# A change to a kernel

A Trainium2 kernel in raw Bass. Each change is traced through the code before it is run; then its result is given, and at the end why.

## The inputs

From the reference program:

~~~python
D_MODEL = 1024
BATCH = 1
SEQ = 128
DEPTH = 1
DEC_BATCH = 1
DEC_SEQ = 2048
PAST_LEN = 128
GRID_W = 64
N_DIR = 2
D_MIX = D_MODEL
NORM_EPS = 1e-6
D_LRU = D_MIX // 4
LRU_BLOCKS = 4
LRU_BW = D_LRU // LRU_BLOCKS
CONV_W = 4
LRU_C = 8.0
D_RW = 3 * D_MIX // 8
RW_HD = 64
RW_HEADS = D_RW // RW_HD
RW_R_W = 64
RW_R_A = 64
RW_R_G = 128
RW_GN_EPS = 64e-5
D_GLA = D_MIX - D_LRU - D_RW
GLA_HEADS = 4
GLA_DV = D_GLA // GLA_HEADS
GLA_DK = GLA_DV // 2
D_GLA_K = GLA_HEADS * GLA_DK
GLA_R = 16
GLA_TAU = 16.0
GLA_CHUNK = 64
RW_COLS = 3 * D_RW + 2 * RW_R_W + 2 * RW_R_A + RW_R_G
GLA_COLS = 2 * D_GLA_K + 2 * D_GLA + N_DIR * GLA_R
N_IN = 2 * D_LRU + RW_COLS + GLA_COLS
N_EXPERTS = 16
D_EXPERT = 1024
EC_FACTOR = 2
kernel_name = 'hybrid_lru_rwkv7_gla_ec_moe_diffusion_step'
~~~

The reference program's inputs, by name, type and shape:

~~~text
x_prompt: float32 [1, 128, 1024]
x_sample: float32 [1, 2048, 1024]
c: float32 [1, 1024]
state_lru: float32 [1, 1, 2, 256]
state_rwkv: float32 [1, 1, 2, 6, 64, 64]
state_gla: float32 [1, 1, 2, 4, 48, 96]
c_ctx: float32 [1024]
norm1_g: float32 [1, 1024]
norm2_g: float32 [1, 1024]
w_ada: float32 [1, 1024, 6144]
b_ada: float32 [1, 6144]
w_in: float32 [1, 1024, 3232]
lru_conv_w: float32 [1, 4, 256]
lru_conv_b: float32 [1, 256]
lru_wa: float32 [1, 2, 4, 64, 64]
lru_ba: float32 [1, 2, 256]
lru_wx: float32 [1, 2, 4, 64, 64]
lru_bx: float32 [1, 2, 256]
lru_lambda: float32 [1, 2, 256]
rw_mu: float32 [1, 2, 1536]
rw_w0: float32 [1, 2, 384]
rw_w2: float32 [1, 2, 64, 384]
rw_a0: float32 [1, 2, 384]
rw_a2: float32 [1, 2, 64, 384]
rw_g2: float32 [1, 128, 384]
rw_kk: float32 [1, 384]
rw_ka: float32 [1, 384]
rw_rk: float32 [1, 2, 6, 64]
rw_ln_w: float32 [1, 384]
rw_ln_b: float32 [1, 384]
gla_wg2: float32 [1, 2, 16, 192]
gla_bg: float32 [1, 2, 192]
gla_norm_w: float32 [1, 4, 96]
w_out: float32 [1, 1024, 1024]
w_router: float32 [1, 1024, 16]
w_gate: float32 [1, 16, 1024, 1024]
w_up: float32 [1, 16, 1024, 1024]
w_down: float32 [1, 16, 1024, 1024]
final_norm_g: float32 [1024]
~~~

## The kernel

This version passes the check below. Parts that the changes do not touch are left out, as marked.

~~~python
from contextlib import ExitStack
import numpy as np
import concourse.bass as bass
from concourse import mybir
F32 = mybir.dt.float32
F32R = mybir.dt.float32r
U32 = mybir.dt.uint32
ALU = mybir.AluOpType
ACT = mybir.ActivationFunctionType
AX = mybir.AxisListType
P = 128
D = 1024
KD = D // P
T_CTX, T_LAT = 128, 2048
T = T_CTX + T_LAT
# ... lines 16 to 30 left out
N_IN = GLA0 + 2 * D_GLA_K + 2 * D_GLA + 2 * GLA_R
# ... lines 32 to 36 left out
N_EXP, D_EXP = 16, 1024
CAP_LAT, CAP_CTX = 2 * T_LAT // N_EXP, 2 * T_CTX // N_EXP
EPS = 1e-6
# ... lines 40 to 50 left out
    def sb(self, name, shape, dt=F32):
        return self.stack.enter_context(self.nc.sbuf_tensor(f"{self.name}_{name}", shape, dt))
    def ps(self, name, shape=(P, BANK)):
        return self.stack.enter_context(self.nc.psum_tensor(f"{self.name}_{name}", list(shape), F32))
    def sem(self, name):
        self.sems[name] = self.nc.alloc_semaphore(name=f"{self.name}_{name}")
        return self.sems[name]
    def sem2(self, name):
        return [self.sem(f"{name}_{u}") for u in range(2)]
    def block(self):
        return self.nc.Block()
# ... lines 62 to 64 left out
        self.ident, self.g_row = st.sb("ident", [P, P]), st.sb("g", [P, D])
# ... lines 66 to 69 left out
        self.x_in = st.sem2("x_in")
# ... lines 71 to 74 left out
def stage_modulation(nc, parts, c, c_ctx, w_ada, b_ada):
    NB, RING = MOD_FIRST // BANK, 4
    assert MOD_FIRST == 2 * D and NB == 4
    with Stage(nc, "mod") as st:
# ... lines 79 to 91 left out
        with st.block() as block:
            @block.sync
            def _(sp):
                sp.dma_start(cvec[:, 0, :], c_ctx.rearrange("(p k) -> p k", k=KD)).then_inc(cvec_in, 16)
                sp.dma_start(cvec[:, 1, :], c[0].rearrange("(p k) -> p k", k=KD)).then_inc(cvec_in, 16)
                for n in range(2 * NB):
                    if n >= RING:
                        sp.wait_ge(half_done, n - RING + 1)
                    sp.dma_start(w[n % RING][:, :, :], wv[:, n % 2 * (KD // 2):(n % 2 + 1) * (KD // 2), cols(n // 2)]).then_inc(w_in[n % RING], 16)
                    if n == 0:
                        for v in range(2):
                            sp.dma_start(out[v:v + 1, :], b_ada[:, 0:MOD_FIRST]).then_inc(bias_in, 16)
                        sp.dma_start(parts.ident[:, :], parts.sources[3]).then_inc(parts.ident_in, 16)
                sp.dma_start(parts.g_row[:, :], parts.sources[2].to_broadcast([P, D])).then_inc(parts.g_in, 16)
                parts.load_x(sp, 0)
                parts.load_x(sp, 1)
            @block.scalar
            def _(act):
                act.wait_ge(cvec_in, 32)
                act.activation(sil[:, :, :], cvec[:, :, :].rearrange("p v k -> p k v"), ACT.Silu).then_inc(silu_done, 1)
                for b in range(2):
                    for v in range(2):
                        act.wait_ge(spread_mm, 2 * b + v + 1)
                        act.copy(parts.shift_row[:, v, row_cols(b)], spread[v][:, :]).then_inc(parts.shift_done, 1)
# ... lines 116 to 141 left out
            def _(dve):
# ... lines 143 to 145 left out
                def scaled(b):
# ... lines 147 to 170 left out
    for at in range(2 * first):
# ... lines 172 to 176 left out
    for at in range(2 * last, tiles + behind):
# ... lines 178 to 180 left out
def load_modulated_norm(sp, st_sem, rows, mods, norm_g, scale_col, shift_col):
    g_row, scale_row, shift_row = rows
# ... lines 183 to 188 left out
        hT = [st.sb(f"hT{n}", [P, KD, T], F32R) for n in ("hi", "lo")]
# ... lines 190 to 194 left out
def project_norm(nc, parts, w_in, hT, vt):
    TILES = T // P
    with Stage(nc, "norm") as st:
        ident, scale_row, shift_row, x, x_in = parts.ident, parts.scale_row, parts.shift_row, parts.x, parts.x_in
        h = [st.sb(f"h{u}", [P, D]) for u in range(2)]
        ss = [st.sb(f"ss{u}", [P, 4]) for u in range(2)]
        w_raw = st.sb("w_raw", [P, KD, P])
        wv = [st.sb(f"wv{n}", [P, KD, D_GLA], F32R) for n in ("hi", "lo")]
# ... lines 203 to 206 left out
        sumsq, meansq, root, rstd, normed, h_ready, turned, high, low, v_mm, v_out, v_stored = (st.sem2(n) for n in (
# ... lines 208 to 218 left out
        with st.block() as block:
# ... lines 220 to 237 left out
            def _(pool):
                def store(u, n, tile, seg):
                    pool.wait_ge(v_out[u], n)
                    for half in range(2):
                        pool.dma_start(grid_rows(vt, tile, seg, half), v[u][64 * half:64 * half + 64, :]).then_inc(v_stored[u], 16)
                tiles(store)
                for u in range(2):
                    pool.wait_ge(v_stored[u], 32 * (9 - u))
            @block.scalar
            def _(act):
# ... lines 248 to 250 left out
                def norm(u, n, tile, seg):
                    act.wait_ge(x_in[u], 16 * n)
                    if n > 1:
                        act.wait_ge(turned[u], n - 1)
                    act.activation(h[u][:, :], x[u][:, :], ACT.Square, accum_out=ss[u][:, 0:1]).then_inc(sumsq[u], 1)
                    act.wait_ge(meansq[u], n)
                    act.activation(ss[u][:, 2:3], ss[u][:, 1:2], ACT.Sqrt).then_inc(root[u], 1)
                    if tile < D_GLA // P:
                        split(tile)
# ... lines 260 to 271 left out
            def _(dve):
                def norm(u, n, tile, seg):
                    dve.wait_ge(sumsq[u], n)
                    dve.tensor_scalar(ss[u][:, 1:2], ss[u][:, 0:1], 1.0 / D, EPS, ALU.mult, ALU.add).then_inc(meansq[u], 1)
                    dve.wait_ge(root[u], n)
                    dve.reciprocal(ss[u][:, 3:4], ss[u][:, 2:3]).then_inc(rstd[u], 1)
                    dve.wait_ge(rstd[u], n)
                    dve.wait_ge(parts.scale_done, 4)
                    dve.scalar_tensor_tensor(h[u][:, :], x[u][:, :], ss[u][:, 3:4], scale_row[:, seg, :], ALU.mult, ALU.mult).then_inc(normed[u], 1)
                    dve.wait_ge(normed[u], n)
                    dve.wait_ge(parts.shift_done, 4)
                    dve.tensor_tensor(h[u][:, :], h[u][:, :], shift_row[:, seg, :], ALU.add).then_inc(h_ready[u], 1)
                    if tile < D_GLA // P:
                        cols = slice(tile * P, (tile + 1) * P)
                        dve.wait_ge(w_high, tile + 1)
                        dve.tensor_tensor(wv[1][:, :, cols], w_raw[:, :, :], wv[0][:, :, cols], ALU.subtract).then_inc(w_low, 1)
# ... lines 288 to 323 left out
    parts = []
# ... lines 325 to 341 left out
def project_and_prepare(nc, a, hT, mods, proj, lact, mixT, rec, v_rows, decay, gate, bonus, vt, grec):
# ... lines 343 to 371 left out
    with Stage(nc, "mix") as st:
        raw = st.sb("raw", [P, KD, P])
# ... lines 374 to 505 left out
        def halo(b):
            t0, tn = MIX_BLOCKS[b]
            lo, hi = max(0, t0 - 1), min(T, t0 + tn + 1)
# ... lines 509 to 526 left out
        with st.block() as block:
            @block.sync
            def _(sp):
# ... lines 530 to 584 left out
                def load_lru(q):
# ... lines 586 to 599 left out
                    lo, hi = max(0, t0 - 2), min(T, t0 + tn + 1)
# ... lines 601 to 615 left out
                def load_lora(l):
# ... lines 617 to 625 left out
                    lo, hi, here = halo(b)
# ... lines 627 to 640 left out
                def load_rw(m, js):
# ... lines 642 to 647 left out
                    lo, hi, here = halo(b)
# ... lines 649 to 807 left out
            def _(pool):
                def store(n):
                    c0, width = MIX_COLS[n // NB]
                    t0, tn = MIX_BLOCKS[n % NB]
                    pool.wait_ge(evacuated, n + 1)
                    pool.dma_start(proj[c0:c0 + width, t0:t0 + tn], out[n % OUTS][0:width, 0:tn]).then_inc(out_stored[n % OUTS], 16)
# ... lines 814 to 1169 left out
            def _(dve):
# ... lines 1171 to 1217 left out
                def convolve(q):
# ... lines 1219 to 1235 left out
                    for s, n in SEGS:
                        for w in (0, 1, 3):
                            o = w - 2
                            lo, hi = max(s, s - o, t0), min(s + n, s + n - o, t0 + tn)
# ... lines 1240 to 1462 left out
    parts = [np.concatenate([m, m], 0) for d in range(2) for m in [j.T for j in joins(d)] + [np.eye(C)]]
# ... lines 1464 to 1466 left out
def stage_scans(nc, parts, rec, decay, v_rows, consts_d, state_in, new_state, o, grec, vt, gla_consts_d, gla_state_in, gla_new_state, gla_o):
# ... lines 1468 to 1477 left out
    with Stage(nc, "scn") as st:
# ... lines 1479 to 1488 left out
        Ti, Ui = ([[st.sb(f"{x}{g}{u}", [P, UN, C]) for g in range(G)] for u in range(2)] for x in ("T", "U"))
# ... lines 1490 to 1552 left out
        with st.block() as block:
            @block.sync
            def _(sp):
# ... lines 1556 to 1558 left out
                def load(c):
                    u, at = c % NB, reached(c)
                    for g in range(G):
                        js, rows = slice(UN * g, UN * (g + 1)), slice(at[g] * C, at[g] * C + C)
                        chunk_rec = rec[g, :, at[g]:at[g] + 1, :, :]
                        sp.dma_start(plain[u][:, js, :].rearrange("p j w -> p (j w)"), chunk_rec.rearrange("p c j w -> p (c j w)")).then_inc(rec_in[u], 16)
                        for j in range(GN):
                            sp.dma_start(grc[u][:, g, j, :].rearrange("p (f t) -> p f t", t=C), grec[j, :, :, rows]).then_inc(grec_in[u], 16)
                        sp.dma_start(SV[u][HIGH, g, :, :, :].rearrange("t j h v -> t (j h v)"), v_rows[rows, :]).then_inc(rec_in[u], 16)
                        for h in range(2):
                            sp.dma_start(Vc[u][HALVES[h], g, :, :], v_rows[rows, :].rearrange("t (j h v) -> h t j v", h=2, j=UN)[h]).then_inc(rec_in[u], 16)
                            sp.dma_start(gv[u][HALVES[h], g, :, :], vt[rows, :].rearrange("t (j h x) -> h t j x", h=2, j=GN)[h]).then_inc(grec_in[u], 16)
                def store(c):
                    u, at = c % 2, reached(c)
                    for g in range(G):
                        rows = gla_o[g, at[g] * C:at[g] * C + C, :]
                        sp.wait_ge(con_in, 48)
                        sp.wait_ge(go_done[g], c + 1)
                        for h in range(2):
                            sp.dma_start(rows.rearrange("t (j h x) -> h t j x", h=2, j=GN)[h], gOs[g][u][HALVES[h], :, :]).then_inc(go_out[g][u], 16)
                    for g in range(G):
                        rows = o[g, at[g] * C:at[g] * C + C, :]
                        sp.wait_ge(con_in, 48)
                        sp.wait_ge(o_done[g], c + 1)
                        for h in range(2):
                            sp.dma_start(rows.rearrange("t (j h v) -> h t j v", h=2, j=UN)[h], Os[g][u][HALVES[h], :, :]).then_inc(o_out[g][u], 16)
# ... lines 1585 to 1944 left out
            def _(dve):
# ... lines 1946 to 1966 left out
                def turned(c, l):
# ... lines 1968 to 2064 left out
class MixParts:
# ... lines 2066 to 2070 left out
        self.g_row, self.scale_row, self.shift_row = st.sb("g", [P, D]), st.sb("scale", [P, 2, D]), st.sb("shift", [P, 2, D])
# ... lines 2072 to 2080 left out
        ln_w, ln_b, norm_w, _, _, _, w_router, ident_d = self.sources
# ... lines 2082 to 2088 left out
    def load_rows(self, sp):
        mods, norm2_g = self.sources[4:6]
# ... lines 2091 to 2100 left out
def stage_mix_out(nc, parts, rw_o, bonus, gate, gla_o, proj, x_prompt, x_sample, mixT, y, h2, probs_lat, probs_ctx):
# ... lines 2102 to 2107 left out
    TILES = T // P
    LAST = 7
    assert D_GLA == D_RW and LRU_K + 2 * UN == KD
    with Stage(nc, "out") as st:
        ident, rw_par, gl_par, wr, w_raw = parts.ident, parts.rw_par, parts.gl_par, parts.wr, parts.w_raw
        g_row, scale_row, shift_row, res_row = parts.g_row, parts.scale_row, parts.shift_row, parts.res_row
# ... lines 2114 to 2117 left out
        wo = [st.sb(f"wo{n}", [P, KD, D], F32R) for n in ("hi", "lo")]
        x, y1, h = ([st.sb(f"{n}{u}", [P, D]) for u in range(2)] for n in ("x", "y1", "h"))
        m_raw = [st.sb(f"m_raw{u}", [P, KD, P]) for u in range(2)]
        m = [[st.sb(f"m{n}{u}", [P, KD, P], F32R) for n in ("hi", "lo")] for u in range(2)]
        hT = [st.sb(f"hT{u}", [P, KD, P]) for u in range(2)]
        ss = [st.sb(f"ss{u}", [P, 8]) for u in range(2)]
# ... lines 2124 to 2129 left out
        rw_in, gl_in, gates_in, gl_gate_in, lru_in, x_in, y_out, h_out = (st.sem2(n) for n in (
# ... lines 2131 to 2157 left out
        with st.block() as block:
# ... lines 2159 to 2280 left out
            def _(act):
# ... lines 2282 to 2295 left out
                def square(t, u):
                    act.wait_ge(res_done, t + 1)
                    if t >= 2:
                        act.wait_ge(h_out[u], 16 * (t // 2))
                        act.wait_ge(turned, 2 * (t - 1))
                    act.activation(h[u][:, :], y1[u][:, :], ACT.Square, accum_out=ss[u][:, 0:1]).then_inc(sumsq, 1)
# ... lines 2302 to 2314 left out
                def roots(t, u):
                    act.wait_ge(rw_var, 2 * (t + 1))
                    act.activation(rw_stat[u][:, 2, :], rw_stat[u][:, 1, :], ACT.Sqrt).then_inc(rw_root, 1)
                    act.wait_ge(gl_var, 2 * (t + 1))
                    act.activation(gl_stat[u][:, 2, :], gl_stat[u][:, 1, :], ACT.Sqrt).then_inc(gl_root, 1)
# ... lines 2320 to 2345 left out
            def _(dve):
# ... lines 2347 to 2389 left out
                def norm(t, u):
                    dve.wait_ge(rows_ready, 2)
                    dve.wait_ge(root, t + 1)
                    dve.reciprocal(ss[u][:, 3:4], ss[u][:, 2:3]).then_inc(rstd, 1)
                    dve.wait_ge(rstd, t + 1)
                    dve.scalar_tensor_tensor(h[u][:, :], y1[u][:, :], ss[u][:, 3:4], scale_row[:, min(t, 1), :], ALU.mult, ALU.mult).then_inc(normed, 1)
                    dve.wait_ge(normed, t + 1)
                    dve.tensor_tensor(h[u][:, :], h[u][:, :], shift_row[:, min(t, 1), :], ALU.add).then_inc(h_ready, 1)
# ... lines 2398 to 2420 left out
                def heads_normed(t, u):
# ... lines 2422 to 2429 left out
                    dve.tensor_tensor(gl_heads(gl_of[u][:, :]), gl_heads(gl_of[u][:, :]), gs[:, 3, :].unsqueeze(2).to_broadcast([P, GLA_HEADS, GLA_DV]), ALU.mult).then_inc(gl_normed, 1)
# ... lines 2431 to 2433 left out
                def top_logit(t, u):
                    dve.wait_ge(logits, t + 1)
                    dve.reduce_max(ss[u][:, 4:5], ps_l[:, 0:N_EXP], AX.X).then_inc(top, 1)
                    dve.wait_ge(top, t + 1)
                    dve.tensor_scalar(ss[u][:, 5:6], ss[u][:, 4:5], -1.0, None, ALU.mult).then_inc(ntop, 1)
                def softmax(t, u):
                    dve.wait_ge(expd, t + 1)
                    dve.reciprocal(ss[u][:, 7:8], ss[u][:, 6:7]).then_inc(inv, 1)
                    dve.wait_ge(inv, t + 1)
                    dve.tensor_scalar(pe_exp[u][:, :], pe_exp[u][:, :], ss[u][:, 7:8], None, ALU.mult).then_inc(probs, 1)
                def keep_probs(t, u):
                    dve.wait_ge(prob_mm, t + 1)
                    dve.tensor_copy(pT[:, rows(t)], ps_p[0:N_EXP, 0:P]).then_inc(prob_out, 1)
# ... lines 2447 to 2450 left out
class Parts:
    BLOCKS = [(0, P), (P, P), (CAP_LAT, CAP_CTX)]
# ... lines 2453 to 2455 left out
    RAW, RING, EARLY = 3, 4, 3
    def __init__(self, st, w_gate, w_up, w_down):
# ... lines 2458 to 2460 left out
        self.rows, self.gates = st.sb("rows_all", [P, 3, N_EXP], U32), st.sb("ctx_gates", [P, N_EXP])
        self.sel = st.sb("sel", [P, N_EXP, 2, 2], U32)
        self.raw = [st.sb(f"raw{b}", [P, KD, self.PW]) for b in range(self.RAW)]
        self.w = [[st.sb(f"w{n}{b}", [P, KD, self.PW], F32R) for n in ("hi", "lo")] for b in range(self.RING)]
        self.raw_in = [st.sem(f"raw_in{b}") for b in range(self.RAW)]
        self.hi_done, self.lo_done, self.used = ([st.sem(f"{n}{b}") for b in range(self.RING)] for n in ("hi_done", "lo_done", "used"))
        self.sel_in = st.sem2("sel_in")
# ... lines 2468 to 2473 left out
def stage_route(nc, parts, probs_lat, probs_ctx, con_d, ident_d, sorted_d, picked, c, c_ctx, w_ada, b_ada, mods):
# ... lines 2475 to 2477 left out
    with Stage(nc, "rte") as st:
        ident, gT, rT, blocks = parts.ident, parts.gates, parts.rows, parts.BLOCKS
# ... lines 2480 to 2485 left out
        at = st.sb("at", [N_EXP, CAP_LAT + CAP_CTX])
# ... lines 2487 to 2503 left out
        with st.block() as block:
            @block.sync
            def _(sp):
# ... lines 2507 to 2512 left out
                sp.dma_start(res[:, :], b_ada[:, MOD_LAST:6 * D].to_broadcast([2, D])).then_inc(res_in, 16)
# ... lines 2514 to 2516 left out
                for k in range(parts.EARLY):
                    sp.dma_start(parts.raw[k][:, :, :], parts.source(0, k)).then_inc(parts.raw_in[k], 16)
# ... lines 2519 to 2523 left out
                sp.dma_start(picked.rearrange("(p t) x -> p (t x)", t=RUN), pair[:, :, :].rearrange("p t x -> p (t x)")).then_inc(picked_out, 16)
                sp.wait_ge(biased, 2)
                sp.dma_start(mods[:, MOD_LAST:6 * D], res[:, :]).then_inc(res_stored, 16)
                sp.wait_ge(res_stored, 16)
            @block.gpsimd
            def _(pool):
                pool.wait_ge(out_done, 6)
                pool.wait_ge(picked_out, 16)
                for e in range(2):
                    pick(pool, parts, picked, e)
            @block.scalar
            def _(act):
                act.wait_ge(cvec_in, 32)
                act.activation(sil[:, :, :], cvec[:, :, :].rearrange("p v k -> p k v"), ACT.Silu).then_inc(silu_done, 1)
                for k in range(parts.EARLY):
                    act.wait_ge(parts.raw_in[k], 16)
                    act.copy(parts.w[k][0][:, :, :], parts.raw[k][:, :, :]).then_inc(parts.hi_done[k], 1)
            @block.vector
            def _(dve):
# ... lines 2543 to 2561 left out
                def merge():
# ... lines 2563 to 2569 left out
                    for lists in (4, 2, 1):
                        dst = half[u][:, 0:lists, :]
                        dve.tensor_tensor(dst, src[:, 0:2 * lists:2, :], src[:, 1:2 * lists:2, ::-1], ALU.max).then_inc(merged, 1)
# ... lines 2573 to 2585 left out
                def places():
# ... lines 2587 to 2601 left out
                    step(dve.scalar_tensor_tensor(skip[:, :], begin[:, :], float(RUN), end[:, :], ALU.add, ALU.subtract))
                    dve.wait_ge(con_in, 32)
                    slots = order[0:N_EXP, :]
                    dve.tensor_scalar(step_at[:, RUNS - 1, :], slots, first_at[0:N_EXP, :], None, ALU.add).then_inc(counted, 1)
# ... lines 2606 to 2628 left out
                dve.tensor_copy(gT[0:CAP_CTX, :], ps_g[0:CAP_CTX, 0:N_EXP]).then_inc(out_done, 1)
                dve.wait_ge(turned_r, 1)
                for b, (s0, n) in enumerate(blocks):
                    dve.tensor_copy(rT[0:n, b, :], ps_r[0:n, b * N_EXP:(b + 1) * N_EXP]).then_inc(out_done, 1)
            @block.tensor
            def _(pe):
                pe.wait_ge(silu_done, 1)
                for u in range(2):
                    pe.wait_ge(w_in[u], 16)
                    for k in range(KD):
                        mm = pe.matmul(ps_m[u][0:2, :], sil[:, k, :], w[u][:, k, :], start=k == 0, stop=k == KD - 1)
                    mm.then_inc(product, 1)
                pe.wait_ge(con_in, 32)
                pe.wait_ge(cfound, 3 * NC8)
                pe.transpose(ps_g[0:CAP_CTX, 0:N_EXP], cval[:, :], ident[0:N_EXP, 0:N_EXP]).then_inc(turned_g, 1)
                pe.wait_ge(placed, 2)
                for b, (s0, n) in enumerate(blocks):
                    mm = pe.transpose(ps_r[0:n, b * N_EXP:(b + 1) * N_EXP], at[:, s0:s0 + n], ident[0:N_EXP, 0:N_EXP])
                mm.then_inc(turned_r, 1)
def pick(pool, parts, picked, e):
# ... lines 2649 to 2655 stand in the diff
    GU, PARTS, RAW, RING = parts.GU, parts.COUNT, parts.RAW, parts.RING
    part_source, part_count = parts.source, parts.count
# ... lines 2658 to 2663 stand in the diff
        xT = [st.sb(f"xT{n}", [P, KD, N_SLOT], F32R) for n in ("hi", "lo")]
        hid = [st.sb(f"hid{n}", [P, KE, N_SLOT], F32R) for n in ("hi", "lo")]
        sil, act_in, yoT = (st.sb(n, [P, 2, N_SLOT]) for n in ("sil", "act_in", "yoT"))
        ps_g, ps_u, ps_o, ps_t = ([st.ps(f"{n}{b}") for b in range(2)] for n in ("g", "u", "o", "t"))
        par_in = st.sem("par_in")
        gathered, turned, scattered, empty_zero = st.sem("gathered"), st.sem("turned"), st.sem("scattered"), st.sem("empty_zero")
        gate_mm, up_mm, silu_done, prod_done, hid_hi, hid_lo = (st.sem(n) for n in (
# ... lines 2671 to 2681 stand in the diff
                for v in range(2):
                    sp.dma_start(res_row[:, v, :], mods[v:v + 1, 5 * D:6 * D].to_broadcast([P, D])).then_inc(par_in, 16)
                def body(e, more):
                    for k in range(PARTS):
                        if k < parts.EARLY and isinstance(e, int) and e == 0:
# ... lines 2687 to 2693 stand in the diff
                def row(e, b, n):
                    return rows_all[0:n, b, e:e + 1] if b == 2 else sel[0:n, e, b, 0:1]
                def gather(e):
                    pool.wait_ge(empty_zero, 1)
                    pool.wait_ge(sel_in[e % 2], 32 * (e // 2 + 1))
                    for b, (s0, n) in enumerate(blocks):
                        pool.indirect_dma_start(out=xs[0:n, b, :], out_offset=None, in_=h2,
                                                in_offset=bass.IndirectOffsetOnAxis(ap=row(e, b, n), axis=0)).then_inc(gathered, 16)
                gather(0)
                for e in range(N_EXP):
                    if e + 1 < N_EXP:
                        pool.wait_ge(turned, KD * (e + 1))
                        gather(e + 1)
                    if e + 2 < N_EXP:
# ... lines 2708 to 2719 stand in the diff
                    for k in range(KD):
                        if expert is not None:
                            pe.wait_ge(hid_lo, KE * expert + k + 1)
                        for i, (wp, xp) in enumerate(((1, 0), (0, 1), (0, 0))):
# ... lines 2724 to 2726 left out
                def part_ready(e, k):
                    pe.wait_ge(hi_done[k % RING], part_count(e, k, RING))
                    pe.wait_ge(lo_done[k % RING], part_count(e, k, RING))
                def turn(e, k):
# ... lines 2731 to 2734 left out
                    for b in range(len(blocks)):
                        mm = pe.transpose(ps_g[k % 2][:, b * P:(b + 1) * P], xs[:, b, k * P:(k + 1) * P], ident[:, :])
                    mm.then_inc(turned, 1)
                def back(e, i):
                    pe.wait_ge(yt_done[i % 2], KD // 2 * e + i // 2 + 1)
                    pe.wait_ge(scaled[i % 2], KD // 2 * e + i // 2)
                    for b, (s0, n) in enumerate(blocks):
                        mm = pe.transpose(ps_t[i % 2][0:n, b * P:(b + 1) * P], yoT[:, i % 2, s0:s0 + n], ident[:, :])
                    mm.then_inc(back_mm[i % 2], 1)
                def body(e, more):
                    for u in range(2):
                        pe.wait_ge(x_lo[u], KD // 2 * (e + 1))
                    for q in range(GU // 2):
                        for s, (ps, done) in enumerate(((ps_g, gate_mm), (ps_u, up_mm))):
                            k = 2 * q + s
                            part_ready(e, k)
                            for tile in range(2):
# ... lines 2752 to 2761 left out
                                if k == 0 and tile == 0 and not (isinstance(e, int) and e == 0):
# ... lines 2763 to 2779 left out
                experts(pe, body)
                back(N_EXP - 1, KD - 1)
            @block.scalar
            def _(act):
                def split(e, k):
                    act.wait_ge(raw_in[k % RAW], 16 * part_count(e, k, RAW))
                    act.wait_ge(used[k % RING], part_count(e, k, RING) - 1)
                    act.copy(w[k % RING][0][:, :, :], raw[k % RAW][:, :, :]).then_inc(hi_done[k % RING], 1)
# ... lines 2788 to 2793 stand in the diff
                            if f % 2:
                                act.wait_ge(used[2 * q % RING], part_count(e, 2 * q, RING))
                            else:
# ... lines 2797 to 2800 left out
                        for f in (2 * q, 2 * q + 1):
                            act.wait_ge(prod_done, KE * e + f + 1)
                            if q == 0:
                                for u in range(2):
# ... lines 2805 to 2810 stand in the diff
                        if i % 2:
                            act.wait_ge(used[(GU + i // 2) % RING], part_count(e, GU + i // 2, RING))
                        else:
                            act.wait_ge(down_mm[0], KD // 2 * e + i // 2 + 1)
                        act.wait_ge(back_mm[i % 2], KD // 2 * e + i // 2)
# ... lines 2816 to 2826 stand in the diff
                    dve.wait_ge(hi_done[k % RING], part_count(e, k, RING))
                    dve.tensor_tensor(w[k % RING][1][:, :, :], raw[k % RAW][:, :, :], w[k % RING][0][:, :, :], ALU.subtract).then_inc(lo_done[k % RING], 1)
                def x_low(e, k):
                    dve.wait_ge(x_hi[k % 2], KD // 2 * e + k // 2 + 1)
                    dve.tensor_tensor(xT[1][:, k, :], ps_g[k % 2][:, 0:N_SLOT], xT[0][:, k, :], ALU.subtract).then_inc(x_lo[k % 2], 1)
                def scale(e, i):
# ... lines 2833 to 2835 left out
                    if i == 0:
                        dve.wait_ge(scattered, 48 * e)
                    for b, (s0, n) in enumerate(blocks):
                        gate = ctx_gates[0:n, bass.ds(e, 1)] if b == 2 else sel[0:n, bass.ds(e, 1), b, 1].bitcast(F32)
# ... lines 2840 to 2845 stand in the diff
                            scale(e - 1, KD - 1)
                        split(e, 2 * q + RING)
                        for f in (2 * q, 2 * q + 1):
                            dve.wait_ge(silu_done, KE * e + f + 1)
                            if f % 2:
                                dve.wait_ge(used[(2 * q + 1) % RING], part_count(e, 2 * q + 1, RING))
                            else:
                                dve.wait_ge(up_mm, KE // 2 * e + q + 1)
                            dve.wait_ge(hid_lo, KE * e + f - (1 if f >= 2 else f))
                            dve.tensor_tensor(act_in[:, f % 2, :], ps_u[f % 2][:, 0:N_SLOT], sil[:, f % 2, :], ALU.mult).then_inc(prod_done, 1)
                        for f in (2 * q, 2 * q + 1):
# ... lines 2857 to 2862 stand in the diff
                        if i:
# ... lines 2864 to 2930 stand in the diff
    mods, proj, mixT = scratch("mods", (2, 6 * D)), scratch("proj", (N_IN, T)), scratch("mixT", (D, T))
    rec, gate, bonus = scratch("rec", (2, P, NCH, D_RW // P, REC)), scratch("gate", (D_RW, T)), scratch("bonus", (D_RW, T))
    decay = scratch("decay", (P, 2, D_RW // P, NCH))
    o_rw, o_gla = scratch("o_rw", (2, T, D_RW)), scratch("o_gla", (2, T, D_GLA))
    v_rows, lact = scratch("v_rows", (T, D_RW)), scratch("lact", (2, P, T))
    vt, grec = scratch("vt", (T, D_GLA)), scratch("grec", (GLA_HEADS // 2, P, GREC // C, T))
    y, h2 = scratch("y", (T, D)), scratch("h2", (T, D))
    probs_lat, probs_ctx, sorted_d = scratch("probs_lat", (N_EXP, T_LAT)), scratch("probs_ctx", (N_EXP, T_CTX)), scratch("sorted", (P, CAP_LAT))
    picked = scratch("picked", (P * CAP_LAT, 2), U32)
    stage_mixers(nc, a, mods, proj, lact, mixT, rec, v_rows, decay, gate, bonus, vt, grec)
    with Stage(nc, "mixp") as st:
        parts = MixParts(st, a["rw_ln_w"], a["rw_ln_b"], a["gla_norm_w"], a["w_out"], mods, a["norm2_g"], a["w_router"], a["ident"])
        stage_scans(nc, parts, rec, decay, v_rows, a["rwkv_con"], a["state_rwkv"], a["new_rwkv"], o_rw,
                    grec, vt, a["gla_con"], a["state_gla"], a["new_gla"], o_gla)
        stage_mix_out(nc, parts, o_rw, bonus, gate, o_gla, proj, a["x_prompt"], a["x_sample"], mixT, y, h2, probs_lat, probs_ctx)
    with Stage(nc, "exp") as st:
# ... lines 2947 to 2954 stand in the diff
    import concourse.bacc as _bacc
    from concourse.bass_utils import run_bass_kernel_spmd as _run
    nc = _bacc.Bacc("TRN2", target_bir_lowering=False, num_devices=1)
# ... lines 2958 to 2969 left out
~~~

## The check

Each version is built for the chip and then run in the instruction-level simulator with its race detector on. The run must end, and the outputs must be finite and agree with the reference within bounds. A version can fail by a data race, a semaphore race, a deadlock, NaN or inf, wrong values, a read of memory that it has not written, or a refusal by the build. The simulator fills memory that was never written with NaN and refuses most reads of bytes that still belong to an earlier tile.

## Change 1, to the kernel above

~~~diff
--- before.py
+++ after.py
@@ -2649,7 +2649,7 @@
     for b in range(2):
         pool.indirect_dma_start(out=parts.sel[0:P, e, b, :], out_offset=None, in_=picked,
                                 in_offset=bass.IndirectOffsetOnAxis(ap=parts.rows[0:P, b, e:e + 1], axis=0)).then_inc(parts.sel_in[e % 2], 16)
-def stage_experts(nc, parts, h2, y, mods, picked):
+def stage_experts(nc, parts, h2, y, mods, picked, final_g, y_prompt, y_sample):
     blocks = parts.BLOCKS
     N_SLOT = CAP_LAT + CAP_CTX
     KE = D_EXP // P
@@ -2658,6 +2658,10 @@
     ident, rows_all, ctx_gates, sel, raw, w = parts.ident, parts.rows, parts.gates, parts.sel, parts.raw, parts.w
     raw_in, hi_done, lo_done, used, sel_in = parts.raw_in, parts.hi_done, parts.lo_done, parts.used, parts.sel_in
     assert KD == KE
+    TILES, HELD, FIRST = T // P, 9, 8
+    E1, E2 = N_EXP - 2, N_EXP - 1
+    LATE1, LATE2 = TILES, TILES + len(blocks)
+    BATCHES = ((0, FIRST), (FIRST, TILES), (LATE1, LATE2), (LATE2, LATE2 + len(blocks)))
     with Stage(nc, "moe") as st:
         res_row = st.sb("res", [P, 2, D])
         xs, yo = st.sb("xs", [P, 3, D]), st.sb("yo", [P, 3, D])
@@ -2671,11 +2675,29 @@
             "gate_mm", "up_mm", "silu_done", "prod_done", "hid_hi", "hid_lo"))
         x_hi, x_lo, down_mm, yt_done, back_mm, scaled = (st.sem2(n) for n in (
             "x_hi", "x_lo", "down_mm", "yt_done", "back_mm", "scaled"))
+        f_row, f_x, f_sq = st.sb("f_row", [P, D]), [st.sb(f"f_x{u}", [P, D]) for u in range(HELD)], st.sb("f_sq", [P, D])
+        f_stat = st.sb("f_stat", [P, 4, BATCHES[-1][1]])
+        out_rowf, out_rows = st.sb("out_rowf", [P, 2, 2]), st.sb("out_rows", [P, 2, 2], U32)
+        f_in, f_stored = ([st.sem(f"{n}{u}") for u in range(HELD)] for n in ("f_in", "f_stored"))
+        f_row_in, f_cleared, f_squared, f_mean, f_root, f_rstd, f_normed, f_added = (st.sem(n) for n in (
+            "f_row_in", "f_cleared", "f_squared", "f_mean", "f_root", "f_rstd", "f_normed", "f_added"))
+        out_indexed, late1_in, late2_in, late1_out, late2_out = (st.sem(n) for n in (
+            "out_indexed", "late1_in", "late2_in", "late1_out", "late2_out"))
+        def held(b):
+            return (TILES - 1 - b) // HELD + 1
+        def late(which, b):
+            n = blocks[b][1]
+            if which:
+                return xs[0:n, b, :]
+            return raw[b // 2][0:n, :, :].rearrange("p k c -> p (k c)")[:, b % 2 * D:(b % 2 + 1) * D]
+        def is_expert(e, which):
+            return isinstance(e, int) and e == which
         def experts(eng, body):
             body(0, True)
-            with eng.Fori(1, N_EXP - 1) as e:
+            with eng.Fori(1, E1) as e:
                 body(e, True)
-            body(N_EXP - 1, False)
+            body(E1, True)
+            body(E2, False)
         with st.block() as block:
             @block.sync
             def _(sp):
@@ -2687,7 +2709,33 @@
                             continue
                         sp.wait_ge(lo_done[(k - RAW) % RING], part_count(e, k - RAW, RING))
                         sp.dma_start(raw[k % RAW][:, :, :], part_source(e, k)).then_inc(raw_in[k % RAW], 16)
+                        if k == 0 and is_expert(e, E1):
+                            sp.dma_start(f_row[:, :], final_g.unsqueeze(0).to_broadcast([P, D])).then_inc(f_row_in, 16)
+                        if is_expert(e, E1):
+                            for t in {8: (0, 1), 9: (2, 3), 10: (4, 5), 11: (6, 7)}.get(k, ()):
+                                load_tile(t)
+                        if is_expert(e, E2):
+                            for t in {0: (8,), 7: (9, 10), 8: (11, 12), 9: (13,), 10: (14, 15), 11: (16,)}.get(k, ()):
+                                if t >= HELD:
+                                    store_tile(t - HELD)
+                                load_tile(t)
+                def load_tile(t):
+                    u = t % HELD
+                    if t == 0:
+                        sp.wait_ge(scattered, 48 * E1)
+                    if t >= HELD:
+                        sp.wait_ge(f_stored[u], 16)
+                    sp.dma_start(f_x[u][:, :], y[t * P:(t + 1) * P, :]).then_inc(f_in[u], 16)
+                def store_tile(t):
+                    u = t % HELD
+                    sp.wait_ge(f_normed, t + 1)
+                    dst = y_prompt[0] if t == 0 else y_sample[0, (t - 1) * P:t * P, :]
+                    sp.dma_start(dst, f_x[u][:, :]).then_inc(f_stored[u], 16)
                 experts(sp, body)
+                for t in range(TILES - HELD, TILES):
+                    store_tile(t)
+                for u in range(HELD):
+                    sp.wait_ge(f_stored[u], 16 * held(u))
             @block.gpsimd
             def _(pool):
                 pool.memset(xs[:, 2, :], 0.0).then_inc(empty_zero, 1)
@@ -2708,12 +2756,38 @@
                         pick(pool, parts, picked, e + 2)
                     if e:
                         pool.wait_ge(scattered, 48 * e)
+                    if e == E2:
+                        break
                     for u in range(2):
                         pool.wait_ge(scaled[u], KD // 2 * (e + 1))
+                    if e == E1:
+                        for u in range(HELD):
+                            pool.wait_ge(f_in[u], 16 * held(u))
                     for b, (s0, n) in enumerate(blocks):
                         pool.indirect_dma_start(out=y, out_offset=bass.IndirectOffsetOnAxis(ap=row(e, b, n), axis=0),
                                                 in_=yo[0:n, b, :], in_offset=None, compute_op=ALU.add).then_inc(scattered, 16)
-                pool.wait_ge(scattered, 48 * N_EXP)
+                def gather_late(which, sem):
+                    for b, (s0, n) in enumerate(blocks):
+                        pool.indirect_dma_start(out=late(which, b), out_offset=None, in_=y,
+                                                in_offset=bass.IndirectOffsetOnAxis(ap=row(E1 + which, b, n), axis=0)).then_inc(sem, 16)
+                def scatter_late(which, sem):
+                    for b, (s0, n) in enumerate(blocks):
+                        pool.wait_ge(f_normed, (LATE1, LATE2)[which] + b + 1)
+                        dst, at = (y_prompt[0], rows_all[0:n, b, E1 + which:E1 + which + 1]) if b == 2 else (y_sample[0], out_rows[0:n, which, b:b + 1])
+                        pool.indirect_dma_start(out=dst, out_offset=bass.IndirectOffsetOnAxis(ap=at, axis=0),
+                                                in_=late(which, b), in_offset=None).then_inc(sem, 16)
+                pool.wait_ge(turned, KD * N_EXP)
+                gather_late(1, late2_in)
+                for k in (9, 10):
+                    pool.wait_ge(lo_done[k % RING], part_count(E2, k, RING))
+                gather_late(0, late1_in)
+                pool.wait_ge(out_indexed, 3)
+                for u in range(HELD):
+                    pool.wait_ge(f_stored[u], 16 * held(u))
+                scatter_late(0, late1_out)
+                pool.wait_ge(late1_out, 48)
+                scatter_late(1, late2_out)
+                pool.wait_ge(late2_out, 48)
             @block.tensor
             def _(pe):
                 def product(ps, b, tile, x, expert=None):
@@ -2788,6 +2862,48 @@
                 def x_high(e, k):
                     act.wait_ge(turned, KD * e + k + 1)
                     act.copy(xT[0][:, k, :], ps_g[k % 2][:, 0:N_SLOT]).then_inc(x_hi[k % 2], 1)
+                def square(t):
+                    u = t % HELD
+                    act.wait_ge(f_in[u], 16 * (t // HELD + 1))
+                    if t:
+                        act.wait_ge(f_squared, t)
+                    act.activation(f_sq[:, :], f_x[u][:, :], ACT.Square, accum_out=f_stat[:, 0, t:t + 1]).then_inc(f_squared, 1)
+                def square_late(which, b):
+                    n, at = blocks[b][1], (LATE1, LATE2)[which] + b
+                    act.wait_ge(f_squared, at)
+                    if which:
+                        act.wait_ge(f_added, len(blocks) + b + 1)
+                    else:
+                        act.wait_ge(late1_in, 48)
+                    act.activation(f_sq[0:n, :], late(which, b), ACT.Square, accum_out=f_stat[0:n, 0, at:at + 1]).then_inc(f_squared, 1)
+                def roots(x):
+                    lo, hi = BATCHES[x]
+                    act.wait_ge(f_mean, x + 1)
+                    act.activation(f_stat[:, 2, lo:hi], f_stat[:, 1, lo:hi], ACT.Sqrt).then_inc(f_root, 1)
+                def finish_gated(e, q):
+                    if is_expert(e, E1) and q == 2:
+                        act.wait_ge(f_cleared, 1)
+                    if is_expert(e, E1) and q >= 2:
+                        for t in range(4 * (q - 2), 4 * (q - 1)):
+                            square(t)
+                    if is_expert(e, E2) and q >= 2:
+                        for t in range(FIRST + 4 * (q - 2), FIRST + 4 * (q - 1)):
+                            square(t)
+                def finish_down(e, i):
+                    if is_expert(e, E1) and i == 0:
+                        roots(0)
+                    if is_expert(e, E2):
+                        if i == 0:
+                            square(TILES - 1)
+                        elif i == 1:
+                            roots(1)
+                        elif i == 5:
+                            square_late(0, 0)
+                        elif i == 6:
+                            square_late(0, 1)
+                            square_late(0, 2)
+                        elif i == 7:
+                            roots(2)
                 def body(e, more):
                     for q in range(GU // 2):
                         for f in (2 * q, 2 * q + 1):
@@ -2805,6 +2921,7 @@
                                     act.wait_ge(yt_done[u], KD // 2 * e)
                             act.copy(hid[0][:, f, :], act_in[:, f % 2, :]).then_inc(hid_hi, 1)
                         split(e, 2 * q + 1 + RING)
+                        finish_gated(e, q)
                     for i in range(KD):
                         if more:
                             x_high(e + 1, i)
@@ -2816,11 +2933,15 @@
                         act.copy(yoT[:, i % 2, :], ps_o[i % 2][:, 0:N_SLOT]).then_inc(yt_done[i % 2], 1)
                         if more and i % 2:
                             split(e + 1, i // 2)
+                        finish_down(e, i)
                 for k in range(parts.EARLY, RING):
                     split(0, k)
                 for k in range(KD):
                     x_high(0, k)
                 experts(act, body)
+                for b in range(len(blocks)):
+                    square_late(1, b)
+                roots(3)
             @block.vector
             def _(dve):
                 def split(e, k):
@@ -2840,6 +2961,63 @@
                         last = dve.scalar_tensor_tensor(yo[0:n, b, cols], ps_t[i % 2][0:n, b * P:(b + 1) * P], gate,
                                                         res_row[0:n, 0 if b == 2 else 1, cols], ALU.mult, ALU.mult)
                     last.then_inc(scaled[i % 2], 1)
+                def mean_squares(x):
+                    lo, hi = BATCHES[x]
+                    dve.wait_ge(f_squared, hi)
+                    dve.tensor_scalar(f_stat[:, 1, lo:hi], f_stat[:, 0, lo:hi], 1.0 / D, EPS, ALU.mult, ALU.add).then_inc(f_mean, 1)
+                def inverse_roots(x):
+                    lo, hi = BATCHES[x]
+                    dve.wait_ge(f_root, x + 1)
+                    dve.reciprocal(f_stat[:, 3, lo:hi], f_stat[:, 2, lo:hi]).then_inc(f_rstd, 1)
+                def norm(t):
+                    x = f_x[t % HELD]
+                    dve.wait_ge(f_rstd, 1 if t < FIRST else 2)
+                    dve.wait_ge(f_row_in, 16)
+                    dve.scalar_tensor_tensor(x[:, :], x[:, :], f_stat[:, 3, t:t + 1], f_row[:, :], ALU.mult, ALU.mult).then_inc(f_normed, 1)
+                def norm_late(which, b):
+                    n, at = blocks[b][1], (LATE1, LATE2)[which] + b
+                    dve.wait_ge(f_rstd, 3 + which)
+                    dve.scalar_tensor_tensor(late(which, b), late(which, b), f_stat[0:n, 3, at:at + 1], f_row[0:n, :], ALU.mult, ALU.mult).then_inc(f_normed, 1)
+                def add_late(b, lo, hi):
+                    n, x = blocks[b][1], late(1, b)
+                    dve.wait_ge(late2_in, 48)
+                    dve.tensor_tensor(x[:, lo * P:hi * P], x[:, lo * P:hi * P], yo[0:n, b, lo * P:hi * P], ALU.add).then_inc(f_added, 1)
+                def output_rows():
+                    for u in range(2):
+                        dve.wait_ge(sel_in[u], 32 * N_EXP // 2)
+                    dve.tensor_copy(out_rowf[:, :, :], sel[:, E1:N_EXP, :, 0]).then_inc(out_indexed, 1)
+                    dve.wait_ge(out_indexed, 1)
+                    dve.tensor_scalar(out_rowf[:, :, :], out_rowf[:, :, :], float(-T_CTX), None, ALU.add).then_inc(out_indexed, 1)
+                    dve.wait_ge(out_indexed, 2)
+                    dve.tensor_copy(out_rows[:, :, :], out_rowf[:, :, :]).then_inc(out_indexed, 1)
+                def finish_gated(e, q):
+                    if is_expert(e, E1) and q == 0:
+                        dve.memset(f_stat[:, :, :], 1.0).then_inc(f_cleared, 1)
+                    if is_expert(e, E2):
+                        for t in ((3, 4), (5, 6), (7,), ())[q]:
+                            norm(t)
+                        if q == 3:
+                            output_rows()
+                def finish_down(e, i):
+                    if is_expert(e, E1):
+                        if i == 0:
+                            mean_squares(0)
+                        elif i == 1:
+                            inverse_roots(0)
+                        elif i % 2 == 0:
+                            norm(i // 2 - 1)
+                    if is_expert(e, E2):
+                        if i == 1:
+                            mean_squares(1)
+                        elif i == 2:
+                            inverse_roots(1)
+                        if 2 <= i < 7:
+                            for t in range(FIRST + 2 * (i - 2), min(TILES, FIRST + 2 * (i - 1))):
+                                norm(t)
+                        if i == 7:
+                            mean_squares(2)
+                            for b in range(len(blocks)):
+                                add_late(b, 0, KD - 2)
                 def body(e, more):
                     for q in range(GU // 2):
                         if q == 0 and not (isinstance(e, int) and e == 0):
@@ -2857,6 +3035,7 @@
                             dve.wait_ge(hid_hi, KE * e + f + 1)
                             dve.tensor_tensor(hid[1][:, f, :], act_in[:, f % 2, :], hid[0][:, f, :], ALU.subtract).then_inc(hid_lo, 1)
                         split(e, 2 * q + 1 + RING)
+                        finish_gated(e, q)
                     for i in range(KD):
                         if more:
                             x_low(e + 1, i)
@@ -2864,67 +3043,24 @@
                             scale(e, i - 1)
                         if more and i % 2:
                             split(e + 1, i // 2)
+                        finish_down(e, i)
                 for k in range(RING):
                     split(0, k)
                 for k in range(KD):
                     x_low(0, k)
                 experts(dve, body)
                 scale(N_EXP - 1, KD - 1)
-def stage_final(nc, y, final_g, y_prompt, y_sample):
-    TILES, RING = T // P, 4
-    with Stage(nc, "fin") as st:
-        g_row = st.sb("g", [P, D])
-        x, sq, out = ([st.sb(f"{n}{u}", [P, D]) for u in range(RING)] for n in ("x", "sq", "o"))
-        ss = [st.sb(f"ss{u}", [P, 4]) for u in range(RING)]
-        row_in = st.sem("row_in")
-        x_in, sumsq, meansq, root, rstd, normed, stored = ([st.sem(f"{n}{u}") for u in range(RING)] for n in (
-            "x_in", "sumsq", "meansq", "root", "rstd", "normed", "stored"))
-        with st.block() as block:
-            @block.sync
-            def _(sp):
-                def load(t):
-                    u, n = t % RING, t // RING
-                    if n:
-                        sp.wait_ge(normed[u], n)
-                    sp.dma_start(x[u][:, :], y[t * P:(t + 1) * P, :]).then_inc(x_in[u], 16)
-                def store(t):
-                    u, n = t % RING, t // RING
-                    sp.wait_ge(row_in, 16)
-                    sp.wait_ge(normed[u], n + 1)
-                    dst = y_prompt[0] if t == 0 else y_sample[0, (t - 1) * P:t * P, :]
-                    sp.dma_start(dst, out[u][:, :]).then_inc(stored[u], 16)
-                for t in range(2):
-                    load(t)
-                sp.dma_start(g_row[:, :], final_g.unsqueeze(0).to_broadcast([P, D])).then_inc(row_in, 16)
-                for t in range(2, RING):
-                    load(t)
-                for t in range(TILES):
-                    store(t)
-                    if t + RING < TILES:
-                        load(t + RING)
-                for u in range(RING):
-                    sp.wait_ge(stored[u], 16 * ((TILES - 1 - u) // RING + 1))
-            @block.scalar
-            def _(act):
-                for t in range(TILES):
-                    u, n = t % RING, t // RING
-                    act.wait_ge(x_in[u], 16 * (n + 1))
-                    act.activation(sq[u][:, :], x[u][:, :], ACT.Square, accum_out=ss[u][:, 0:1]).then_inc(sumsq[u], 1)
-                    act.wait_ge(meansq[u], n + 1)
-                    act.activation(ss[u][:, 2:3], ss[u][:, 1:2], ACT.Sqrt).then_inc(root[u], 1)
-            @block.vector
-            def _(dve):
-                for t in range(TILES):
-                    u, n = t % RING, t // RING
-                    dve.wait_ge(sumsq[u], n + 1)
-                    dve.tensor_scalar(ss[u][:, 1:2], ss[u][:, 0:1], 1.0 / D, EPS, ALU.mult, ALU.add).then_inc(meansq[u], 1)
-                    dve.wait_ge(root[u], n + 1)
-                    dve.reciprocal(ss[u][:, 3:4], ss[u][:, 2:3]).then_inc(rstd[u], 1)
-                    dve.wait_ge(rstd[u], n + 1)
-                    if n:
-                        dve.wait_ge(stored[u], 16 * n)
-                    dve.wait_ge(row_in, 16)
-                    dve.scalar_tensor_tensor(out[u][:, :], x[u][:, :], ss[u][:, 3:4], g_row[:, :], ALU.mult, ALU.mult).then_inc(normed[u], 1)
+                for u in range(2):
+                    dve.wait_ge(scaled[u], KD // 2 * N_EXP)
+                for b in range(len(blocks)):
+                    add_late(b, KD - 2, KD)
+                inverse_roots(2)
+                for b in range(len(blocks)):
+                    norm_late(0, b)
+                mean_squares(3)
+                inverse_roots(3)
+                for b in range(len(blocks)):
+                    norm_late(1, b)
 def build_program(nc, a):
     def scratch(name, shape, dt=F32):
         return nc.dram_tensor(name, list(shape), dt, kind="Internal").ap()
@@ -2947,8 +3083,7 @@
         parts = Parts(st, a["w_gate"], a["w_up"], a["w_down"])
         stage_route(nc, parts, probs_lat, probs_ctx, a["gla_con"][:, 2 * (LEVELS + 1) * C:], a["ident"], sorted_d, picked,
                     a["c"], a["c_ctx"], a["w_ada"], a["b_ada"], mods)
-        stage_experts(nc, parts, h2, y, mods, picked)
-    stage_final(nc, y, a["final_norm_g"], a["y_prompt"], a["y_sample"])
+        stage_experts(nc, parts, h2, y, mods, picked, a["final_norm_g"], a["y_prompt"], a["y_sample"])
 _OUTS = [("y_prompt", (1, T_CTX, D)), ("y_sample", (1, T_LAT, D)), ("new_lru", (1, 1, 2, D_LRU)),
          ("new_rwkv", (1, 1, 2, RW_HEADS, RW_HD, RW_HD)), ("new_gla", (1, 1, 2, GLA_HEADS, GLA_DK, GLA_DV))]
 def kernel(**inputs):
~~~

### Trace

1. Hunks in order.
- `stage_experts` takes `final_g, y_prompt, y_sample`. Constants are TILES 17, HELD 9, FIRST 8, E1 14, E2 15, LATE1 17, LATE2 20, and BATCHES ends at 23.
- New SBUF: `f_row`, nine `f_x`, `f_sq`, `f_stat`, `out_rowf`, `out_rows`. New semaphores are added, and `late()` reuses `xs` and `raw`. The loop runs 1..13, then E1 and E2 are written out.
- SP loads and stores tiles between weight parts.
- Pool holds back expert 14's scatter, drops expert 15's, gathers late rows and scatters them to the outputs.
- ACT gets squares and roots. DVE gets means, reciprocals, norms, `add_late` and `output_rows`.
- `stage_final` and its call go, together with all its own waits and buffers.

2. Do the tiles hold the right `y`? `load_tile(0)` waits `scattered` at 48*14 = 672, so experts 0..13 have landed. Expert 14's scatter waits `f_in[u]` at `16 * held(u)`: held is 2 for u = 0..7 and 1 for u = 8, which covers all 17 loads. Expert 15's sum is formed in `xs` from `y` (after `scattered` 720) plus `yo`. A row picked by both experts is written by `scatter_late(0)`, then by `scatter_late(1)` after `late1_out` 48. The values agree with the reference order.

3. Can SP, ACT, DVE and Pool wait in a circle? First trip, E1: tiles 0..7 load at k = 8..11. ACT squares 0..3 at q = 2 and 4..7 at q = 3. SP k = 11 needs `lo_done` of part 8, whose `split` comes before ACT's squares. Tile 0 needs `scale(13, 7)`, done by DVE in q = 0. Middle trip, E2: k = 7 stores 0, 1; k = 8 stores 2, 3; k = 9 stores 4; k = 10 stores 5, 6. DVE norms 0, 1, 2 at i = 2, 4, 6 of E1, then 3, 4 at q = 0 and 5, 6 at q = 1. Last, k = 11 stores 7 (normed at q = 2) and loads 16. Then all `f_in` are met, expert 14 scatters, and `scale(15, 0)` at i = 1 passes its wait at 720. No cycle appears.

4. Are slots reused safely? `load_tile(9)` waits `f_stored[0]` 16, the full increment of the store, and that store waited `f_normed` 1. The norm waited on `f_rstd`, which follows every square of the batch. That closes both the ACT read and the DMA read.

5. Is `raw` free for `gather_late(0)`? b = 0, 1 fill the 2048 elements of `raw[0]` and b = 2 uses `raw[1]`. Parts 9 and 10 last sat there (9 % 3 = 0, 10 % 3 = 1), and Pool waits `lo_done` of both; DVE's split had waited `hi_done`. Part 11 uses `raw[2]`. `xs` is freed by `turned` 128. Closed by these waits.

6. Index rows: `sel_in[u]` reaches 32 * 8 = 256, exactly the awaited value. `out_rowf` takes column 0, subtracts 128 and goes to U32, each step waited by `out_indexed` 1, 2, 3. Sample rows then lie in 0..2047. Context rows go to `y_prompt[0]` unshifted. Pool also waits every `f_stored` before scattering, so the plain stores are complete.

7. `f_stat`: 23 columns are memset to 1.0, and ACT waits `f_cleared` before the first accumulator write. For b = 2, only 32 partitions are written and the rest stay 1.0, so no NaN arises there. Counts: `f_squared` 8, 17, 20, 23; `f_mean` and `f_root` 1..4; `f_added` 3 then 6. All match.

8. `add_late(b, 0, KD - 2)` at i = 7 reads `yo` columns 0..767. Which wait covers the same engine's writes by `scale(15, 5)` (columns 640..767)? `back(15, 6)` waits only `scaled[0]`, which covers scales 0 to 4. `back(15, 7)` waits `scaled[1]` at 63, but nothing printed before the add waits on that transpose. `f_squared` 20 and `late2_in` 48 do not lead back to it. The wait on both `scaled` at 64 stands only before the second `add_late`. The Trainium skill (VectorE page) says that the drain does not make a same-engine read-after-write safe, although one intervening op removed the staleness measured there; here scale 6 and a mean lie between. Three lines of `scale` are left out. This is a possible race for a detector that goes by semaphores.

9. Space. Is the growth small? It is not: 11 rows of 4096 bytes. Old bytes per partition:
- `raw` 3 * 8 * 256 * 4 = 24576
- `w` 4 * 2 * 8192 = 65536
- `rows` 192, `gates` 64, `sel` 256, `ident` 512
- `res` 8192
- `xs` and `yo` 24576
- `xT` and `hid`, each 2 * 8 * 288 * 4 = 18432, together 36864
- `sil`, `act_in`, `yoT` 3 * 2304 = 6912

The sum is 167680. PW = 256 follows from `late()`, which needs 2 * D elements in `raw[0]`, and from 8 gate/up plus 4 down parts.

10. New bytes: `f_row` 4096, `f_x` 9 * 4096 = 36864, `f_sq` 4096, `f_stat` 4 * 23 * 4 = 368, `out_rowf` 16, `out_rows` 16. The sum is 45456, and the total is 213136. By the Trainium skill's SBUF page a partition has 224 KiB active and about 208 KiB after the 16 KiB descriptor scratch: 229376 - 16384 = 212992. The total is over by 144 bytes, before any padding. Could some of these not be alive together? `Parts` is made in the enclosing "exp" stage, and `ident`, `sel`, `raw` and `w` are used inside the block. The "moe" buffers all belong to one stage, entered on one stack. Nothing overlaps, and removing `stage_final` frees nothing because its buffers were never alive at the same time.

11. Weighing. The handshakes of steps 2 to 7 close. Two places stay open: the unwaited read of `yo` and the space. The space comes first, since it is met at allocation on every schedule; the margin is thin and the page gives the limit as approximate. Should the allocator have a little more room, the `yo` read is the next risk. The forecast is a refusal by the build for lack of SBUF.

Verdict before the run: the build refuses it (chance of passing: 36 in 100).

### Result

The version failed with a data race.

~~~text
RaceCondition: Single-core race (core 0)
READ(moe_yo) without proper synchronization with prior op WRITE(moe_yo) which is DVE instruction #4389, but this READ is only synchronized with DVE instructions through #4386.
Prior Instruction I-41014 : DVE TensorScalarPtr wait:S[moe_back_mm_1]>=63 out=[dt.float32@moe_yo_set+640:[[3072, 128], [1, 128]]] in=[dt.float32@moe_t1_set:[[512, 128], [1, 128]], dt.float32@exp_sel_set+61:[[64, 128], [4, 1]], dt.float32@moe_res_set+1664:[[2048, 128], [1, 128]]] op0=AluOpType.mult reverse0=False op1=AluOpType.mult reverse1=False apply_transpose=False is_tensor_scalar_addr=False is_scalar_tensor_tensor=True is_tensor_tensor_scan=False negate_second_output=False 
Current Instruction I-41028 : DVE TensorTensor wait:S[moe_late2_in]>=48 out=[dt.float32@moe_xs_set:[[3072, 128], [1, 768]]] in=[dt.float32@moe_xs_set:[[3072, 128], [1, 768]], dt.float32@moe_yo_set:[[3072, 128], [1, 768]]] op=AluOpType.add  update:S[moe_f_added]++1
~~~

## Trying a fix

Step 8 found this. The prior write, #4389 (wait moe_back_mm_1 >= 63, output at moe_yo_set+640), opens scale(15, 5); the read of 768 columns is add_late(0, 0, KD - 2), whose printed wait is moe_late2_in >= 48. Needed: scaled[1] at 63 before the first adds.

~~~diff
--- before.py
+++ after.py
@@ -3017,4 +3017,5 @@
                         if i == 7:
                             mean_squares(2)
+                            dve.wait_ge(scaled[1], KD // 2 * N_EXP - 1)
                             for b in range(len(blocks)):
                                 add_late(b, 0, KD - 2)
~~~

The 63rd increment of scaled[1] sits on the last write of scale(15, 5), so it covers scales 0 to 5; scales 0, 2 and 4 also come through back(15, 6). The increment to 64 belongs to scale(15, 7), later on the same engine, so neither a circle nor a semaphore race arises. No space is added. The run had not passed the first add, so a fault in the late norms or scatters may remain. Chance of passing: 85 in 100.

The patched version passed the check.

The run confirms that the named read is now ordered and that nothing behind it fails in the simulator; the patched version was not run on a chip. The patch cures the fault: the wait makes the order. It gives up only the freedom of the first adds to begin before `scale(15, 5)` ends. That scales 0, 2 and 4 "come through back(15, 6)" rests on left-out lines of `scale`; #4386 bears it out.

## Why change 1 failed

By the checker's rule, a DVE read needs a wait or an explicit drain even after a DVE write. Before the change `yo` was read only by Pool's scatter, behind `scaled[u]` at `KD // 2 * (e + 1)`.

On a chip harm is unlikely. The VectorE page says the drain does not protect such a read, but that one intervening DVE op removed the staleness measured; here `scale(15, 6)` alone puts three in between. This pair was not run on a chip.

The trace in hindsight. Step 8 found the exact pair and the missing wait, then called it only "a possible race"; the missing path is fixed by the code, not by the schedule.

Steps 9 to 11 led the forecast astray. Step 9's sum of 167680 bytes and step 10's of 213136 are false: `CAP_CTX` is 2 * 128 // 16 = 16, so `N_SLOT` is 272, not 288. `xT` and `hid` then take 34816 bytes together, `sil`, `act_in` and `yoT` take 6528, and the total is 210704, which is 2288 below 212992. Step 7's "32 partitions" for b = 2 is false for the same reason: the count is 16. Step 10 also took "about 208 KiB" as a hard 212992, and step 11 ranked the supposed 144-byte excess as "met at allocation on every schedule". The version was built and reached the simulator, so the refusal did not happen, and the patched version passed with no space freed. Even had the sum been right, the page's figure is approximate and could not settle a margin of 144 bytes. Before the run, the printed placement of `add_late(b, 0, KD - 2)` at i = 7, against the wait on `scaled` at 64 only after the loop, was the stronger evidence, with only three lines of `scale` unseen, and should have ranked first.

To carry over. When a change makes an instruction read a buffer that its own engine filled earlier, compute the highest producer count any earlier wait proves and compare it with the last columns read. Compute every buffer size from the printed constants before ranking a small space excess above a missing wait.
